# A change to a kernel

A Trainium2 kernel in raw Bass. Each change is traced through the code before it is run; then its result is given, and at the end why.

## The inputs

From the reference program:

~~~python
D_MODEL = 1024
BATCH = 1
SEQ = 512
DEPTH = 1
DEC_BATCH = 8
DEC_SEQ = 4
PAST_LEN = 4096
PAGE_SIZE = 128
RET_HEADS = 4
RET_DK = 128
RET_DV = 128
GLA_HEADS = 4
GLA_DK = 64
GLA_DV = 128
GLA_GATE_RANK = 16
GLA_GATE_TAU = 16.0
D_FF = 2816
CONV_WIDTH = 3
CHUNK = 64
ROPE_BASE = 10000.0
EPS = 1e-6
SPLIT_SIZES = (RET_HEADS * RET_DK, RET_HEADS * RET_DK, RET_HEADS * RET_DV, RET_HEADS * RET_DV,
               GLA_HEADS * GLA_DK, GLA_HEADS * GLA_DK, GLA_HEADS * GLA_DV, GLA_HEADS * GLA_DV,
               GLA_GATE_RANK, D_MODEL, D_MODEL)
D_IN = (2 * RET_HEADS * RET_DK + 2 * RET_HEADS * RET_DV + 2 * GLA_HEADS * GLA_DK
        + 2 * GLA_HEADS * GLA_DV + GLA_GATE_RANK + 2 * D_MODEL)
kernel_name = 'hybrid_retention_gla_convffn_step'
_drawn_inputs = setup_inputs
def setup_inputs(seed: int = 0) -> dict:
    key = jax.random.key(seed)
    ks = jax.random.split(key, 24)
    f32 = jnp.float32
    def nrm(k, shape, scale):
        return jax.random.normal(k, shape, f32) * scale
    def gain(k, shape):
        return 1.0 + 0.02 * jax.random.normal(k, shape, f32)
    return {
        'x_prompt': nrm(ks[0], (BATCH, SEQ, D_MODEL), 1.0),
        'x_sample': nrm(ks[1], (DEC_BATCH, DEC_SEQ, D_MODEL), 1.0),
        'state_ret': nrm(ks[2], (DEPTH, DEC_BATCH, RET_HEADS, RET_DK, RET_DV), 0.3),
        'state_gla': nrm(ks[3], (DEPTH, DEC_BATCH, GLA_HEADS, GLA_DK, GLA_DV), 0.3),
        'cache_conv': nrm(ks[4], (DEPTH, DEC_BATCH, CONV_WIDTH - 1, D_FF), 1.0),
        'ln1': gain(ks[5], (DEPTH, D_MODEL)),
        'w_in': nrm(ks[6], (DEPTH, D_MODEL, D_IN), D_MODEL ** -0.5),
        'w_gate_up': nrm(ks[7], (DEPTH, GLA_GATE_RANK, GLA_HEADS * GLA_DK), GLA_GATE_RANK ** -0.5),
        'b_gate_up': nrm(ks[8], (DEPTH, GLA_HEADS * GLA_DK), 0.1),
        'g_ret': gain(ks[9], (DEPTH, RET_HEADS * RET_DV)),
        'g_gla': gain(ks[10], (DEPTH, GLA_HEADS * GLA_DV)),
        'w_ret_out': nrm(ks[11], (DEPTH, RET_HEADS * RET_DV, D_MODEL), (RET_HEADS * RET_DV) ** -0.5),
        'w_gla_out': nrm(ks[12], (DEPTH, GLA_HEADS * GLA_DV, D_MODEL), (GLA_HEADS * GLA_DV) ** -0.5),
        'w_o': nrm(ks[13], (DEPTH, D_MODEL, D_MODEL), D_MODEL ** -0.5),
        'ln2': gain(ks[14], (DEPTH, D_MODEL)),
        'w_up': nrm(ks[15], (DEPTH, D_MODEL, 2 * D_FF), D_MODEL ** -0.5),
        'conv_w': nrm(ks[16], (DEPTH, CONV_WIDTH, D_FF), CONV_WIDTH ** -0.5),
        'conv_b': nrm(ks[17], (DEPTH, D_FF), 0.02),
        'w_down': nrm(ks[18], (DEPTH, D_FF, D_MODEL), D_FF ** -0.5),
        'ln_f': gain(ks[19], (D_MODEL,)),
    }
def setup_inputs(seed=0):
    import zlib
    import numpy as np
    out = dict(_drawn_inputs(seed))
    spreads = {}
    factors = {'g_ret': 8.0, 'g_gla': 8.0, 'ln2': 2.74, 'conv_b': 5.473, 'ln_f': 2.84}
    for name, (base, spread) in spreads.items():
        noise = np.random.default_rng([zlib.crc32(name.encode()), seed]).standard_normal(out[name].shape)
        drawn = base * np.exp(spread * noise) if base else spread * noise
        out[name] = __import__('jax').numpy.asarray(drawn.astype(out[name].dtype))
    for name, factor in factors.items():
        out[name] = (out[name] * factor).astype(out[name].dtype)
    return out
~~~

## The kernel

This version passes the check below. Parts that the changes do not touch are left out, as marked.

~~~python
from contextlib import ExitStack
import numpy as np
import concourse.bass as bass
from concourse import mybir
F32 = mybir.dt.float32
F32R = mybir.dt.float32r
U32 = mybir.dt.uint32
ALU = mybir.AluOpType
ACT = mybir.ActivationFunctionType
P = 128
D_MODEL, SEQ, DEC_BATCH, DEC_SEQ, PAST_LEN = 1024, 512, 8, 4, 4096
HEADS, RET_DK, DV, GLA_DK, RANK = 4, 128, 128, 64, 16
D_FF, CONV_WIDTH, CHUNK, EPS = 2816, 3, 64, 1e-6
NS = DEC_BATCH * DEC_SEQ
NT = SEQ + NS
HALF = NT // 2
NJ = SEQ // P
NC = SEQ // CHUNK
KD = D_MODEL // P
KF = D_FF // P
UC = 256
# ... lines 22 to 24 left out
MG = MR + D_MODEL
HEAD_UNITS = [("gq", GQ), ("gk", GK), ("ga", GA), ("gv", GV), ("gv", GV + UC), ("rq", RQ), ("rq", RQ + UC),
              ("rk", RK), ("rk", RK + UC), ("rv", RV), ("rv", RV + UC), ("gg", GG), ("gg", GG + UC),
              ("rg", RG), ("rg", RG + UC)]
U_GA = 2
U_GATE = len(HEAD_UNITS)
GATES = [("gate", 0, 0), ("gate", 1, 0), ("out", None, 0)]
for _q in range(1, 4):
    GATES += [("four", 0, _q), ("three", 0, _q), ("four", 1, _q), ("three", 1, _q), ("out", None, _q)]
U_BLOCK = U_GATE + 3
U_WO = U_GATE + len(GATES)
# ... lines 36 to 44 stand in the diff
PARTS = 7 * MD
V_LN1, V_LN2, V_LNF, V_GRET, V_GGLA, V_CW, V_CB = 0, 8, 16, 24, 28, 32, 32 + 3 * KF
NV = V_CB + KF
C1_ID, C1_ONE, C1_EPS, C1_N = 0, 128, 256, 264
C2_DS, C2_QD, C2_TL, C2_TLS, C2_BM, C2_U, C2_U4, C2_N = 0, 128, 256, 260, 264, 272, 400, 432
def constants():
    f = np.float32
    c1 = np.zeros((P, C1_N), f)
    c1[:, C1_ID:C1_ID + P] = np.eye(P)
    c1[:, C1_ONE:C1_ONE + P] = 1.0
    c1[:, C1_EPS] = EPS
# ... lines 56 to 59 left out
    same = (s[:, None] // DEC_SEQ == s[None, :] // DEC_SEQ) & (s[:, None] <= s[None, :])
# ... lines 61 to 98 left out
    after = {
        (1, 0): [("vec",)], (1, 1): [("cache",)], (2, 1): [("sc",)], (3, 0): [("z",), ("zs",), ("la",)], (3, 1): [("v", 0)],
        (4, 0): [("v", 1)], (4, 1): [("b", 0), ("v", 2), ("ex", 0), ("ws", 0), ("ws", 1)],
        (5, 0): [("v", 3)], (5, 1): [("kt", 0), ("ws", 2), ("gs", 0), ("rope", 0)],
        (6, 0): [("gu", 0), ("gt", 0), ("rope", 1)], (6, 1): [("go", 0), ("gx", 0), ("rope", 2)],
        (7, 0): [("b", 1), ("gw", 1), ("rope", 3)], (7, 1): [("ex", 1), ("rope", 4)],
# ... lines 105 to 127 left out
    order = [("n1",), ("split", 1)]
# ... lines 129 to 145 left out
def build(nc, A, O):
# ... lines 147 to 153 left out
    UB = KD * UC * 4
    raw = [at(f"raw{s}", [P, KD, UC], UB * s) for s in range(2)]
    whi = [at(f"whi{s}", [P, KD, UC], UB * (2 + s), F32R) for s in range(2)]
    wlo = [at(f"wlo{s}", [P, KD, UC], UB * (4 + s), F32R) for s in range(2)]
    o = 6 * UB
    resid = at("resid", [P, KD, NT], o)
    a0 = o + KD * T
    nhi = at("nhi", [P, KD, NT], a0, F32R)
    nlo = at("nlo", [P, KD, NT], a0 + KD * T, F32R)
    y_nat = at("y_nat", [P, NJ, D_MODEL], 0)
# ... lines 164 to 170 stand in the diff
    tail_nat = at("tail_nat", [P, 8 * P], a0 + 5 * AB)
    y_smp = at("y_smp", [NS, D_MODEL], a0 + 5 * AB)
    assert a0 + 5 * AB + D_MODEL * 4 + T <= a0 + 2 * KD * T
    o = a0 + 2 * KD * T
    c1 = at("c1", [P, C1_N], o)
    vecs = at("vecs", [P, NV], o + C1_N * 4)
    o += (C1_N + NV) * 4
    rstd = at("rstd", [P, NT], o)
    rstd_col = at("rstd_col", [P, 8], o)
    R = o + T
# ... lines 181 to 195 left out
    cache = at("cache", [2 * DEC_BATCH, D_FF], C + (NJ + 1) * D_MODEL * 4)
# ... lines 197 to 270 left out
    BB = KH * HALF * 4
    bhi = [at(f"bhi{s}", [P, KH, HALF], R + KF * T + 2 * s * BB, F32R) for s in range(2)]
    blo = [at(f"blo{s}", [P, KH, HALF], R + KF * T + (2 * s + 1) * BB, F32R) for s in range(2)]
    TB = R + KF * T + 2 * BB
    HB = HALF * 4
    usum, ulow = ([[(at(f"{n}{i}", [P, 4, HALF], TB + 4 * i * HB, dt), 4)] for i in range(4)]
                  for n, dt in (("usum", F32), ("ulow", F32R)))
    uhigh = [[(at("uhigh0", [P, 4, HALF], TB + 16 * HB, F32R), 4)],
# ... lines 279 to 282 left out
    v_sums = nc.dram_tensor("v_sums", [P, len(UP_BLOCKS), 4, 4 * P], F32).ap()
    first.append(at("first2", [P, KH, P], R + KF * T + 3 * BB))
    w_sums = nc.dram_tensor("w_sums", [4, P, MD, KH, P], F32).ap()
# ... lines 286 to 321 left out
    landed = [sem(f"landed{s}") for s in range(2)]
    hi_ready, lo_ready = sem("hi_ready"), sem("lo_ready")
    hi0_part, lo0_part = sem("hi0_part"), sem("lo0_part")
    filled = [sem(f"filled{j}") for j in range(2)]
# ... lines 326 to 372 left out
    HALVES = (slice(0, HALF), slice(HALF, NT))
    PAIR = (slice(0, GLA_DK), slice(GLA_DK, P))
    LOWER, UPPER = slice(0, KH), slice(KH, KF)
    PIECES = (slice(0, 4), slice(4, 8), slice(8, KH))
    B_OF = ((LOWER, HALVES[1]), (LOWER, HALVES[1]), (LOWER, HALVES[0]), (LOWER, HALVES[1]),
            (UPPER, HALVES[1]), (UPPER, HALVES[0]), (UPPER, HALVES[1]))
    T_UP = KH + KH // 2 + 1
# ... lines 380 to 383 left out
    def b_piece(p, i):
        ks, t = B_OF[p]
        return slice(ks.start + PIECES[i].start, ks.start + PIECES[i].stop), t
# ... lines 387 to 394 left out
    def w_block(kh, mh, m):
        return W_DOWN[:, KH * kh:KH * (kh + 1), P * (MD * mh + m):P * (MD * mh + m + 1)]
    def source(u):
        if u < 3:
            return first[u], (first2_in, 16)
# ... lines 400 to 406 left out
    FW = [n + 10 for n in F0]
    FU = [n + 4 for n in FW]
    FD = [n + KF - len(UP_BLOCKS) for n in FU]
# ... lines 410 to 413 left out
    def gate_kind(u):
        return GATES[u - U_GATE][0] if U_GATE <= u < U_WO else UPS[u - U_UP][0] if U_UP <= u < U_DOWN else None
    PIECED = [u for u in range(U_BLOCK, U_DOWN) if u < U_WO or gate_kind(u) in ("four", "three")
              or gate_kind(u) and gate_kind(u - 2) == "four"]
    def pieces(u):
        return (slice(0, 512), slice(512, 1536)) if gate_kind(u) == "three" else (slice(0, 1024), slice(1024, 2048))
    def first_piece(u):
        return PIECED.index(u) + 1
    def blocks(g, q):
        n = 2 * (q - 1) + g
        return 7 * n, n
# ... lines 425 to 430 stand in the diff
        if kind == "out":
            return filled[1], F0[1] + outs(q) + 2
        if kind in ("u", "v"):
            return filled[1], up_fills(1, q) + (1 if kind == "u" else 2)
# ... lines 435 to 443 stand in the diff
        if i in UP_BLOCKS:
            return block_scaled, 2 * up_block(i) + j + 1
        return drained[j], up_fills(j, i) + 2
    def tile(pieces_of, k):
        for t, n in pieces_of:
            if k < n:
                return t[:, k, :]
            k -= n
    W_UP = A["w_up"][0].rearrange("(k p) n -> p k n", p=P)
    def v_block(kh, mh, i):
# ... lines 454 to 460 stand in the diff
        return W_IN[:, 4 * kh:4 * kh + 4, c:c + 3 * UC].rearrange("p k (q c) -> p q k c", c=UC)[:, :, :, P * mh:P * (mh + 1)]
    def gate_sum(g, i):
        return g_sums[:, g, :, i].rearrange("p q (k c) -> p q k c", c=P)
    def aux_wait_filled(eng, name):
        k = USE[name]
        eng.wait_ge(aux_filled[k % 2], k // 2 + 1)
    def aux_wait_drained(eng, name):
        k = USE[name]
        eng.wait_ge(aux_drained[k % 2], k // 2 + 1)
    def aux_take(eng, name):
# ... lines 471 to 492 left out
    def _(sp):
        sp.dma_start(c1[:, :], A["c1"]).then_inc(c1_in, 16)
        sp.dma_start(x_smp[:, :], A["x_sample"].rearrange("b t d -> (b t) d")).then_inc(x_in[NJ], 16)
        xp = A["x_prompt"][0].rearrange("(j p) d -> p j d", p=P)
        w_in = A["w_in"][0].rearrange("(k p) n -> p k n", p=P)
        for c in range(NJ):
            f = slice(2 * P * c, 2 * P * (c + 1))
            sp.dma_start(x_nat[:, :, f], xp[:, :, f]).then_inc(x_in[c], 16)
            sp.dma_start(raw[0][:, 2 * c:2 * c + 2, :], w_in[:, 2 * c:2 * c + 2, HEAD_UNITS[0][1]:HEAD_UNITS[0][1] + UC]
                         ).then_inc(w0_in[c], 16)
        w_o = A["w_o"][0].rearrange("(k p) n -> p k n", p=P)
        w_up = A["w_up"][0].rearrange("(k p) n -> p k n", p=P)
# ... lines 505 to 507 left out
        def load(s, free, first, second, n1=4, n2=4):
            if free is not None:
                if not isinstance(free, int):
                    free = sp.snap(free)
                sp.wait_ge(lo_ready, free)
            sp.dma_start(raw[s][:, 0:n1, :], first).then_inc(landed[s], 16)
            sp.dma_start(raw[s][:, n1:n1 + n2, :], second).then_inc(landed[s], 16)
        def cols(w, c):
            return w[:, 0:4, bass.ds(c, UC)], w[:, 4:8, bass.ds(c, UC)]
        begun = [(i, m) for i in (S_3, S_1, S_4) for m in range(MD)]
        def begin_sums(n):
            for i, m in begun[2 * n:2 * n + 2]:
                sp.dma_start(w_sums[i, :, m], w_block(*{S_1: (0, 1), S_3: (0, 0), S_4: (1, 0)}[i], m)).then_inc(sum_begun[i], 16)
        gs_copies = [(G_3, (0, 0)), (G_1, (0, 1)), (G_4, (1, 0))]
        for u, (_, c) in enumerate(HEAD_UNITS[1:], 1):
            if 3 <= u < 9:
                i, block = gs_copies[(u - 3) // 2]
                g = (u - 3) % 2
                for q in range(3):
# ... lines 527 to 533 stand in the diff
                for k in (0, 4):
                    sp.dma_start(raw[u % 2][:, k:k + 4, 0:RANK], w_in[:, k:k + 4, GA:GA + RANK]).then_inc(landed[u % 2], 16)
                continue
            load(u % 2, u - 1 if u >= 2 else None, *cols(w_in, c))
        def block_load(u, kind, w, c, sums):
            to = flat(raw[u % 2])
            sp.wait_ge(lo_ready, u - 1)
            if kind == "four":
                sp.dma_start(to[:, 0:512].rearrange("p (k c) -> p k c", c=P), w[:, 0:4, c:c + P]).then_inc(landed[u % 2], 16)
                sp.dma_start(to[:, 512:2048], sums[:, 0:3].rearrange("p i c -> p (i c)")).then_inc(landed[u % 2], 16)
            else:
                sp.dma_start(to[:, 0:512], sums[:, G_4]).then_inc(landed[u % 2], 16)
                sp.dma_start(to[:, 512:1536].rearrange("p (k c) -> p k c", c=UC), w[:, 4:8, c:c + UC]
                             ).then_inc(landed[u % 2], 16)
        for n, (kind, g, q) in enumerate(GATES):
            u = U_GATE + n
            c = UC * q
# ... lines 551 to 553 left out
            if kind == "out":
                load(u % 2, u - 1, w_ret[:, :, c:c + UC], w_gla[:, :, c:c + UC])
                continue
            c += (MR, MG)[g]
            if u == U_BLOCK:
                for i in (G_1, G_2, G_3):
                    sp.wait_ge(gs_done[i], 16 * 6)
            elif u == U_BLOCK + 1:
                sp.wait_ge(gs_done[G_4], 16 * 6)
            block_load(u, kind, w_in, c, g_sums[:, g, q - 1])
        for n in range(4):
            load((U_WO + n) % 2, U_WO + n - 1, *cols(w_o, UC * n))
            if n % 2 == 1:
                begin_sums(n // 2)
        for n, (kind, i) in enumerate(UPS):
            u = U_UP + n
# ... lines 570 to 586 stand in the diff
            i = (u - 3) % RING
            if u - 3 >= RING:
                sp.wait_ge(lo_ready, U_DOWN + u - RING + 1)
            if isinstance(A_OF[p], int):
                sp.wait_ge(sum_done[A_OF[p]], 16 * MD)
                w = w_sums[A_OF[p], :, m]
            else:
                w = w_block(*A_OF[p], m)
            sp.dma_start(ring[i][:, :, :], w).then_inc(ring_in[i], 16)
        for j in range(2):
            sp.wait_ge(filled[j], FD[j])
        for u in range(3, 3 + RING):
            ring_load(u)
        for i in range(3):
            aux_wait_drained(sp, ("tail", i))
            c, r = slice(8 * P * i, min(8 * P * (i + 1), D_FF)), 32 * i
            n = c.stop - c.start
            sp.dma_start(O[6][0, 0][:, c], tail_nat[r:r + 2, 0:n]).then_inc(conv_out, 16)
            sp.dma_start(O[7][0].rearrange("b r d -> (b r) d")[:, c], tail_nat[r + 2:r + 18, 0:n]).then_inc(conv_out, 16)
# ... lines 606 to 608 left out
        for j in range(NJ - 1):
            sp.wait_ge(y_done, j + 1)
            sp.dma_start(yp[:, j, :], y_nat[:, j, :]).then_inc(y_out, 16)
        sp.wait_ge(y_done, NJ)
        sp.dma_start(O[1].rearrange("b t d -> (b t) d"), y_smp[:, :]).then_inc(y_out, 16)
        sp.wait_ge(conv_out, 96)
        sp.wait_ge(y_out, 16 * NJ)
    @block.gpsimd
    def _(pool):
# ... lines 618 to 643 left out
        for off, name, n in ((V_LN1, "ln1", KD), (V_LN2, "ln2", KD), (V_GRET, "g_ret", HEADS), (V_GGLA, "g_gla", HEADS),
# ... lines 645 to 744 left out
                    pool.dma_start(s0r[h % 2][:, :, :], A["state_ret"][0, :, h + 2].rearrange("b c v -> c b v")
                                   ).then_inc(s0r_in[h % 2], 16)
            elif s[0] == "rp":
                aux_wait_drained(pool, s)
                pool.dma_start(O[2][0, 0, s[1]], rst[:, :]).then_inc(rst_out, 16)
        def v_weight_sum(n, begun, added):
            pool.wait_ge(vs_begun[n], begun)
            for i in UP_BLOCKS:
                pool.dma_start(v_sum(n, i), added(i), accum_op=ALU.add).then_inc(vs_done[n], 16)
        all_sums = 16 * len(UP_BLOCKS)
# ... lines 755 to 761 stand in the diff
        pool.wait_ge(vs_done[G_2], all_sums)
        v_weight_sum(G_4, all_sums, lambda i: v_sum(G_2, i))
        def weight_sum(i, ms, add):
            pool.wait_ge(sum_begun[i], 16 * MD)
            for m in ms:
                w = w_sums[add, :, m] if isinstance(add, int) else w_block(*add, m)
                pool.dma_start(w_sums[i, :, m], w, accum_op=ALU.add).then_inc(sum_done[i], 16)
        def up_pair(i):
            for j in range(2):
                t = i * 2 + j
# ... lines 772 to 809 left out
    def _(act):
# ... lines 811 to 813 left out
        def hi(u, s, landed_count, slot_free=None):
            act.wait_ge(landed[s], landed_count - (32 if s == 0 else 0))
            if slot_free is not None:
                act.wait_ge(*slot_free)
            c = RANK if u == U_GA else UC
            run(whi[s][:, :, 0:c], raw[s][:, :, 0:c], ACT.Copy, hi_ready)
# ... lines 820 to 833 left out
        for s in ORDER:
            k = s[0]
            if k == "split":
                u = s[1]
                hi(u, u % 2, 32 * (u // 2 + 1), (filled[1], fills(1, u - 2)) if u >= 2 else None)
            elif k == "n1":
                aux_wait_drained(act, "ln1")
                aux_wait_drained(act, ("x", NJ))
                for c in range(NJ):
                    f, ks = 2 * c, slice(2 * c, 2 * c + 2)
# ... lines 844 to 848 left out
                    run(whi[0][:, ks, :], raw[0][:, ks, :], ACT.Copy, hi0_part if c < NJ - 1 else hi_ready)
# ... lines 850 to 860 left out
            elif k == "mt" and s[1] < 2:
                _, u, j = s
                act.wait_ge(filled[j], fills(j, u))
# ... lines 864 to 957 left out
        def next_hi(u):
            v, s = u + 2, u % 2
            if v not in PIECED:
                hi(v, s, 32 * (v // 2 + 1), weights_free(u))
                return
            act.wait_ge(landed[s], 32 * (v // 2 + 1) - (32 if s == 0 else 0))
            act.wait_ge(*weights_free(u))
            for c, ready in zip(pieces(v), (ghi_part, hi_ready)):
                run(flat(whi[s])[:, c], flat(raw[s])[:, c], ACT.Copy, ready)
# ... lines 967 to 972 left out
        def t_high(sums, highs, i):
            sign = (1.0, -1.0, 1.0, -1.0)[i]
            act.wait_ge(t_made, 4 if sums is tsum else 8)
            k = 0
            for n, (t, count) in enumerate(highs[i]):
                if len(sums[i]) > 1:
                    parts = [(t[:, 0:3, :], sums[i][0][0][:, :, :]), (t[:, 3:4, :], sums[i][1][0][:, :, :])]
                else:
                    parts = [(t[:, :, :], sums[i][0][0][:, k:k + count, :])]
                k += count
                for m, (out, in_) in enumerate(parts):
                    ins = act.activation(out, in_, ACT.Copy, scale=sign)
                    if n == len(highs[i]) - 1 and m == len(parts) - 1:
                        ins.then_inc(t_hi, 1)
                    else:
                        st.did(ins)
        for k in range(4):
            run(tile(tsum[0], k), resid[:, k, HALVES[1]], ACT.Copy, t_first, scale=vec(V_LN1 + k))
        for n, (kind, g, q) in enumerate(GATES):
            u = U_GATE + n
            if kind == "gate":
                if g == 1:
                    act.wait_ge(drained[0], F0[0] + 2)
                    sigmoid(1, 0, 1.0)
                    t_high(tsum, thigh, 0)
                    t_high(tsum, thigh, 1)
                    act.wait_ge(drained[1], F0[1] + 2)
                    sigmoid(1, 1, 1.0)
                    next_hi(u)
                    continue
                for j in range(2):
                    if j == 1:
                        next_hi(u)
                    act.wait_ge(drained[j], F0[j] + 1)
                    sigmoid(0, j, 1.0)
            elif kind == "out":
                for j in range(2):
                    if j == 1:
                        next_hi(u)
# ... lines 1012 to 1015 left out
                    if q == 0 and j == 0:
                        act.wait_ge(filled[1], F0[1] + 2)
                        t_high(tsum, thigh, 2)
                        t_high(tsum, thigh, 3)
            elif kind == "four":
# ... lines 1021 to 1033 left out
                next_hi(u)
            else:
                next_hi(u)
                for j in range(2) if g else ():
                    act.wait_ge(block_scaled, 4 * (q - 1) + 3 + j)
                    sigmoid(1, j, 1.0 - 2 * j)
        for n in range(4):
            u = U_WO + n
            for j in range(2):
                f = 2 * n + j
                act.wait_ge(drained[j], FW[j] + n + 1)
                run(nhi[:, f, :], resid[:, f, :], ACT.Copy, n_hi, scale=vec(V_LN2 + f))
                square(f, hsq)
# ... lines 1047 to 1054 stand in the diff
                t = i * 2 + j
                if j == 1 and i in UP_BLOCKS:
                    keep(gact[:, 2 * i, HALVES[0]], ax, b, 0)
                act.wait_ge(drained[j], up_fills(j, i) + 1)
                act.wait_ge(ext_prev, t + 1)
                if j == 1:
                    act.wait_ge(gelu_done, t)
                run(cb[:, 0:CONV], ext[:, 0:CONV], ACT.Identity, cb_first, scale=vec(V_CW + t), bias=vec(V_CB + t))
                if j == 1:
                    next_hi(x)
                if j == 1 and i in UP_BLOCKS:
                    keep(gact[:, 2 * i + 1, HALVES[1]], ax, b, 1)
                act.wait_ge(conv_done, t + 2)
                if i > 0:
# ... lines 1069 to 1077 stand in the diff
                next_hi(x + 1)
# ... lines 1079 to 1087 stand in the diff
            b = 2 * (USE[("tail", i)] % 2)
            run(tail_nat[32 * i:32 * i + 18, 0:P * n], ax[0:18, b:b + 2, :].rearrange("p a b -> p (a b)")[:, 0:P * n],
                ACT.Copy, drained_sem(("tail", i)))
        def high_part(u):
            w, there = source(u)
            act.wait_ge(*there)
            act.wait_ge(part_done, u - 1)
            run(dhi[(U_DOWN + u) % 2][:, :, :], w[:, :, :], ACT.Copy, hi_ready)
        def high_piece(p, i):
            if sums_for(p, i):
                act.wait_ge(t_ready, sums_for(p, i))
# ... lines 1099 to 1115 left out
        def y_rows(f):
            c = slice(P * f, P * (f + 1))
# ... lines 1118 to 1121 left out
        for u in range(PARTS):
# ... lines 1123 to 1139 left out
            if u == 21:
                act.wait_ge(lo_ready, U_DOWN + 22)
# ... lines 1142 to 1178 left out
    def _(dve):
        st = Steps(dve, dve_step)
        def lo(u, s, count):
            dve.wait_ge(hi_ready, count)
            if u == U_GA:
                dve.tensor_tensor(whi[s][:, :, RANK:2 * RANK], raw[s][:, :, 0:RANK], whi[s][:, :, 0:RANK].bitcast(F32),
                                  ALU.subtract).then_inc(lo_ready, 1)
                return
            dve.tensor_tensor(wlo[s][:, :, :], raw[s][:, :, :], whi[s][:, :, :].bitcast(F32), ALU.subtract
                              ).then_inc(lo_ready, 1)
        def scaled(out, j, count):
            dve.wait_ge(filled[j], count)
# ... lines 1191 to 1195 left out
        def add_square(out, places, first):
            n = adds[0]
            dve.wait_ge(sq_done, n + 1)
            if first:
# ... lines 1200 to 1209 left out
        for s in ORDER:
            k = s[0]
            if k == "split":
                lo(s[1], s[1] % 2, s[1] + 1)
            elif k == "n1":
                aux_wait_drained(dve, "ln1")
                aux_wait_drained(dve, ("x", NJ))
                for c in range(NJ):
                    f, ks = 2 * c, slice(2 * c, 2 * c + 2)
# ... lines 1219 to 1224 left out
                    dve.tensor_tensor(wlo[0][:, ks, :], raw[0][:, ks, :], whi[0][:, ks, :].bitcast(F32), ALU.subtract
# ... lines 1226 to 1247 left out
            elif k == "mt" and s[1] >= 2:
                _, u, j = s
                kind, n = HEAD_UNITS[u][0], fills(j, u)
                if kind == "ga":
                    dve.wait_ge(ones_row, 1)
                    dve.wait_ge(filled[1], n)
# ... lines 1254 to 1282 left out
            elif k == "ex":
# ... lines 1284 to 1305 left out
                for h in range(2):
                    r = slice(GLA_DK * h, GLA_DK * (h + 1))
# ... lines 1308 to 1341 left out
            elif k == "gw":
                h = s[1]
                r = slice(GLA_DK * (h % 2), GLA_DK * (h % 2) + GLA_DK)
# ... lines 1345 to 1426 left out
        def next_lo(u):
            v, s = u + 2, u % 2
            if v not in PIECED:
                lo(v, s, v + 1)
                return
            for i, c in enumerate(pieces(v)):
                dve.wait_ge(*((hi_ready, v + 1) if i else (ghi_part, first_piece(v))))
                dve.tensor_tensor(flat(wlo[s])[:, c], flat(raw[s])[:, c], flat(whi[s])[:, c].bitcast(F32), ALU.subtract
                                  ).then_inc(lo_ready if i else glo_part, 1)
        def make_sums(sums, gain, k):
            x0, z0, z1 = resid[:, k, HALVES[0]], resid[:, 4 + k, HALVES[0]], resid[:, 4 + k, HALVES[1]]
            lx, lz = vec(gain + k), vec(gain + 4 + k)
            a, b, c, d = (tile(t, k) for t in sums)
            dve.wait_ge(t_first, (0 if sums is tsum else 4) + k + 1)
            st.did(dve.scalar_tensor_tensor(c, z1, lz, a, op0=ALU.mult, op1=ALU.subtract))
            st.wait()
            st.did(dve.scalar_tensor_tensor(a, x0, lx, a, op0=ALU.mult, op1=ALU.subtract))
            st.did(dve.scalar_tensor_tensor(b, x0, lx, c, op0=ALU.mult, op1=ALU.add))
            st.wait()
            dve.scalar_tensor_tensor(d, z0, lz, b, op0=ALU.mult, op1=ALU.subtract).then_inc(t_made, 1)
        def t_low(sums, lows, highs, i):
            sign = (1.0, -1.0, 1.0, -1.0)[i]
            dve.wait_ge(t_hi, (0 if sums is tsum else 4) + i + 1)
            cuts = sorted({0, 4, *(p[0][1] for p in (lows[i], highs[i]) if len(p) > 1)})
            for k0, k1 in zip(cuts, cuts[1:]):
                def part(pieces_of):
                    k = 0
                    for t, n in pieces_of:
                        if k <= k0 < k + n:
                            return t[:, k0 - k:k1 - k, :]
                        k += n
                ins = dve.scalar_tensor_tensor(part(lows[i]), part(sums[i]), sign, part(highs[i]).bitcast(F32),
                                               op0=ALU.mult, op1=ALU.subtract)
                if k1 == 4:
                    ins.then_inc(t_lo, 1)
                else:
                    st.did(ins)
        def block(g, bank):
            return (ax, mm)[g][:, bank, 0:HALF]
        for n, (kind, g, q) in enumerate(GATES):
            u = U_GATE + n
            if kind == "gate":
                for j in range(2):
                    scaled(gsig[:, 2 * g + j, :], j, F0[j] + g + 1)
                    if g == 1 and j == 0:
                        make_sums(tsum, V_LN1, 2)
                        make_sums(tsum, V_LN1, 3)
                if g == 0:
                    for i in range(2):
                        dve.wait_ge(s0r_out[i], 32)
                    make_sums(tsum, V_LN1, 0)
                    make_sums(tsum, V_LN1, 1)
                    next_lo(u)
                else:
                    t_low(tsum, tlow, thigh, 0)
                    t_low(tsum, tlow, thigh, 1)
            elif kind == "out":
                for j in range(2):
                    m = 2 * q + j
                    for b in range(2):
                        dve.wait_ge(gate_done, 4 * q + 3 + j)
                        dve.wait_ge(filled[b], F0[b] + outs(q) + 1 + j)
                        if b == 0:
                            dve.wait_ge(*((m_lo, m) if j else (lo_ready, u + 1)))
                        if q == 0 and b == 1 and j == 0:
                            next_lo(u - 1)
# ... lines 1493 to 1499 left out
                    if q == 0 and j == 0:
                        t_low(tsum, tlow, thigh, 2)
                next_lo(u)
                if q == 0:
                    t_low(tsum, tlow, thigh, 3)
            elif kind == "four":
# ... lines 1506 to 1513 left out
                next_lo(u)
            else:
# ... lines 1516 to 1528 left out
                next_lo(u)
        for n in range(4):
            u = U_WO + n
            for j in range(2):
                f = 2 * n + j
                dve.wait_ge(filled[j], FW[j] + n + 1)
                dve.tensor_tensor(halves(resid[:, f, :]), slot(j), halves(resid[:, f, :]), ALU.add).then_inc(drained[j], 1)
                dve.wait_ge(n_hi, KD + f + 1)
                dve.wait_ge(drained[j], FW[j] + n + 1)
                dve.scalar_tensor_tensor(nlo[:, f, :], resid[:, f, :], vec(V_LN2 + f), nhi[:, f, :].bitcast(F32),
                                         op0=ALU.mult, op1=ALU.subtract).then_inc(n_lo, 1)
# ... lines 1540 to 1546 stand in the diff
        for i in range(2):
            dve.wait_ge(s0r_out[i], 32)
        def third(low, up):
            dve.tensor_tensor(low, up, low, ALU.subtract).then_inc(t_ready, 1)
        def up_pair(i):
            x, blocked, b = up_unit(i), i in UP_BLOCKS, up_block(i)
            out = gact[:, 2 * i, :], gact[:, 2 * i + 1, :]
            for j in range(2):
                t = i * 2 + j
                dve.wait_ge(conv_done, t + 1)
                dve.wait_ge(ext_prev, t + 1)
                dve.wait_ge(filled[j], up_fills(j, i) + 1)
                st.did(dve.tensor_tensor(ext[:, 2:2 + HALF], mm[:, 2 * j, 0:HALF], rstd[:, 0:HALF], ALU.mult))
                st.did(dve.tensor_tensor(ext[:, 2 + HALF:2 + SEQ], mm[:, 2 * j + 1, 0:SEQ - HALF], rstd[:, HALF:SEQ],
                                         ALU.mult))
                dve.tensor_tensor(seqs[:, :, 2:2 + DEC_SEQ],
                                  mm[:, 2 * j + 1, SEQ - HALF:HALF].rearrange("p (b t) -> p b t", t=DEC_SEQ),
# ... lines 1564 to 1569 stand in the diff
                st.wait()
# ... lines 1571 to 1577 stand in the diff
                st.did(dve.tensor_tensor(out[1][:, HALVES[1]], out[1][:, HALVES[1]], u_sum[:, :], ALU.add))
                st.wait()
                dve.wait_ge(block_done, 7 * b + 4)
                dve.tensor_tensor(out[1][:, HALVES[1]], block(0, 3), out[1][:, HALVES[1]], ALU.add).then_inc(block_added, 1)
                dve.wait_ge(block_done, 7 * b + 5)
                dve.tensor_tensor(out[0][:, HALVES[1]], block(0, 1), u_sum[:, :], ALU.add).then_inc(block_added, 1)
                next_lo(x + 1)
                dve.wait_ge(block_done, 7 * b + 6)
                dve.tensor_tensor(out[0][:, HALVES[0]], block(0, 2), out[0][:, HALVES[0]], ALU.add).then_inc(block_added, 1)
            for j in range(2):
                t = i * 2 + j
                dve.wait_ge(gl_scaled, t + 1)
                if not blocked:
                    dve.wait_ge(filled[j], up_fills(j, i) + 2)
# ... lines 1592 to 1599 left out
                    dve.scalar_tensor_tensor(out[1], out[1], -1.0, gl[1][:, :], op0=ALU.mult, op1=ALU.mult
                                             ).then_inc(block_scaled, 1)
                if j == 0:
                    dve.wait_ge(*gact_made(0, i))
                    dve.wait_ge(b_hi, i + 1)
                    dve.tensor_tensor(blo[0][:, i, :], gact[:, i, HALVES[1]], bhi[0][:, i, :].bitcast(F32), ALU.subtract
                                      ).then_inc(b_lo, 1)
                    dve.tensor_tensor(gact[:, i, HALVES[1]], gact[:, i, HALVES[0]], gact[:, i, HALVES[1]], ALU.subtract
                                      ).then_inc(t_ready, 1)
                    if i > KH // 2:
                        dve.wait_ge(*gact_made(1, i - 1))
# ... lines 1611 to 1623 stand in the diff
        third(gact[:, KH - 1, HALVES[0]], gact[:, KF - 1, HALVES[0]])
        def add_part(u):
            p, m = divmod(u, MD)
            dve.wait_ge(part_done, u + 1)
            if u > 0:
                dve.wait_ge(part_added, u)
            b = (mm, ax, ax, mm, ax, mm, mm)[p][:, m, 0:HALF]
            r1, r2 = resid[:, m, :], resid[:, MD + m, :]
            h0, h1 = HALVES
            if p in (0, 4):
# ... lines 1634 to 1646 left out
        def low_part(u):
            w, _ = source(u)
            s = (U_DOWN + u) % 2
            dve.wait_ge(hi_ready, U_DOWN + u + 1)
            dve.tensor_tensor(dlo[s][:, :, :], w[:, :, :], dhi[s][:, :, :].bitcast(F32), ALU.subtract).then_inc(lo_ready, 1)
        def low_piece(p, i):
            if p == 1:
                dve.wait_ge(lo_ready, U_DOWN + 3)
            dve.wait_ge(b_hi, KH + 3 * (p - 1) + i + 1)
# ... lines 1656 to 1658 left out
        def combine(p, i, a, b, op):
            c = PIECES[i]
            if p == 3:
                dve.wait_ge(b_lo, KH + i + 1)
            elif i == 0:
                dve.wait_ge(b_lo, KH + 12)
# ... lines 1665 to 1716 left out
    def _(pe):
        def product(j, s, jj, ks, xh, xl, first=True, last=True, ready=None, banks=(0, 1)):
            for n, (kw, kx) in enumerate(ks):
                if ready:
                    ready(kx)
                c = slice(P * jj, P * (jj + 1))
                wh, wl = whi[s][:, kw, c], wlo[s][:, kw, c]
                for m, (w, x) in enumerate(((wh, xh), (wh, xl), (wl, xh))):
                    for a in banks:
                        ins = pe.matmul(mm[:, 2 * j + a, 0:HALF], w, x[:, kx, HALF * a:HALF * (a + 1)],
                                        start=first and n == 0 and m == 0, stop=last and n == len(ks) - 1 and m == 2)
# ... lines 1728 to 1781 left out
        def first_unit(c):
            for k in (2 * c, 2 * c + 1):
# ... lines 1784 to 1786 left out
                for j in range(2):
                    ins = product(j, 0, j, [(k, k)], nhi, nlo, first=k == 0, last=k == KD - 1)
                    if k == KD - 1:
                        ins.then_inc(filled[j], 1)
# ... lines 1791 to 1797 left out
        def sample_states(h, sequences):
            for b in sequences:
                t = slice(DEC_SEQ * b, DEC_SEQ * (b + 1))
                small(bank(("ro", h), 1)[:, t], s0r[h % 2][:, b, :], rqs[:, t], start=False, stop=b == DEC_BATCH - 1)
        k_done = 0
        for s in ORDER:
            k = s[0]
            if k in ("mt", "mh"):
# ... lines 1806 to 1813 left out
                if k == "mh":
                    product(j, u % 2, j, every[k_done:s[3]], nhi, nlo, first=k_done == 0, last=False)
                    k_done = s[3]
                    continue
                ins = gate_product() if kind == "ga" else product(j, u % 2, j, every[k_done:], nhi, nlo, first=k_done == 0)
                ins.then_inc(filled[j], 1)
# ... lines 1820 to 1859 left out
            elif k == "gs":
# ... lines 1861 to 1863 left out
                for j in range(NJ):
                    c = slice(P * j, P * (j + 1))
# ... lines 1866 to 1873 left out
            elif k == "gu":
# ... lines 1875 to 1879 left out
                for h in (2 * p, 2 * p + 1):
                    o = slice(GLA_DK * (h % 2), GLA_DK * (h % 2) + GLA_DK)
                    for c in range(NC):
                        t = slice(CHUNK * (c % 2), CHUNK * (c % 2) + CHUNK)
# ... lines 1884 to 1886 left out
            elif k == "go":
# ... lines 1888 to 1896 left out
                for c in range(1, NC):
                    t = slice(CHUNK * c, CHUNK * (c + 1))
# ... lines 1899 to 1901 left out
            elif k in ("gx", "gy"):
# ... lines 1903 to 1914 left out
                for b in range(4) if k == "gx" else range(4, DEC_BATCH):
                    t = slice(DEC_SEQ * b, DEC_SEQ * (b + 1))
# ... lines 1917 to 1938 left out
            elif k == "rs":
                h = s[1]
                aux_take(pe, s)
                for j in range(NJ):
                    c = slice(P * j, P * (j + 1))
# ... lines 1944 to 1972 left out
        def block_product(u, b, bank_of, product, first, step, xh, xl):
# ... lines 1974 to 1987 left out
            for k in range(4):
                c = slice(first + step * k, first + step * k + P)
# ... lines 1990 to 1997 left out
        def four(u, b, bank_of, highs, lows, t_before):
# ... lines 1999 to 2005 left out
        def three(u, b, bank_of, highs, lows, t_before):
# ... lines 2007 to 2009 left out
            block_product(u, b, bank_of, 5, 512, UC, *part_of_n(4, HALVES[0]))
            pe.wait_ge(t_lo, t_before + 4)
            block_product(u, b, bank_of, 6, 512 + P, UC, of(highs[3]), of(lows[3]))
        for n, (kind, g, q) in enumerate(GATES):
            u = U_GATE + n
            if kind == "gate":
                pe.wait_ge(lo_ready, u + 1)
                for j in range(2):
                    pe.wait_ge(drained[j], F0[j] + g)
                    product(j, u % 2, j, every, nhi, nlo).then_inc(filled[j], 1)
            elif kind == "out":
                for j in range(2):
                    for b in range(2):
# ... lines 2023 to 2032 left out
                        product(b, u % 2, j, every[4 * b:4 * b + 4], yhi, ylo).then_inc(filled[b], 1)
            elif kind == "four":
# ... lines 2035 to 2040 left out
                four(u, blocks(g, q)[1], (ax, mm)[g], thigh, tlow, 0)
            else:
                three(u, blocks(g, q)[1], (ax, mm)[g], thigh, tlow, 0)
        with pe.Fori(0, 2) as it:
            for n in range(2):
                u = U_WO + n
                pe.wait_ge(lo_ready, it * 2 + (u + 1))
                for j in range(2):
                    pe.wait_ge(drained[j], it * 2 + (FW[j] + n))
                    ready = (lambda kx: pe.wait_ge(m_lo, kx + 1)) if n == 0 and j == 0 else None
                    product(j, u % 2, j, every, mhi, mlo, ready=ready).then_inc(filled[j], 1)
# ... lines 2052 to 2056 left out
        for n, (kind, i) in enumerate(UPS):
            u = U_UP + n
            if kind in ("u", "v"):
                for j in range(2):
                    pe.wait_ge(drained[j], up_fills(j, i) + (kind == "v"))
                    if u in PIECED and j == 0:
                        pe.wait_ge(glo_part, first_piece(u))
                        product(j, u % 2, j, every[0:4], nhi, nlo, last=False)
                        pe.wait_ge(lo_ready, u + 1)
                        ins = product(j, u % 2, j, every[4:8], nhi, nlo, first=False)
                    else:
                        pe.wait_ge(lo_ready, u + 1)
# ... lines 2069 to 2075 stand in the diff
                three(u, up_block(i), ax, uhigh, ulow, 4)
        def part(u):
            p, m = divmod(u, MD)
            s = (U_DOWN + u) % 2
            pe.wait_ge(lo_ready, U_DOWN + u + 1)
            if m == 0:
                pe.wait_ge(b_lo, KH + 3 * p)
            if p == 0:
                pe.wait_ge(drained[m // 2], FD[m // 2])
            elif p == 1:
# ... lines 2086 to 2090 left out
            for k in range(KH):
                wh, wl, xh, xl = dhi[s][:, k, :], dlo[s][:, k, :], bhi[p % 2][:, k, :], blo[p % 2][:, k, :]
                for n, (w, x) in enumerate(((wh, xh), (wh, xl), (wl, xh))):
                    ins = pe.matmul(b, w, x, start=k == 0 and n == 0 and p != 3, stop=k == KH - 1 and n == 2,
# ... lines 2095 to 2125 left out
        for u in range(PARTS):
            part(u)
            if u == 0:
                pe.wait_ge(ext_saved, KF)
                pe.wait_ge(block_kept, 3 * (6 + len(UP_BLOCKS)))
                pe.wait_ge(block_added, 4 * (6 + len(UP_BLOCKS)))
# ... lines 2132 to 2159 left out
INPUTS = ["x_prompt", "x_sample", "state_ret", "state_gla", "cache_conv", "ln1", "w_in", "w_gate_up", "b_gate_up",
          "g_ret", "g_gla", "w_ret_out", "w_gla_out", "w_o", "ln2", "w_up", "conv_w", "conv_b", "w_down", "ln_f"]
OUTPUTS = [(1, SEQ, D_MODEL), (DEC_BATCH, DEC_SEQ, D_MODEL), (1, 1, HEADS, RET_DK, DV), (1, DEC_BATCH, HEADS, RET_DK, DV),
           (1, 1, HEADS, GLA_DK, DV), (1, DEC_BATCH, HEADS, GLA_DK, DV), (1, 1, CONV_WIDTH - 1, D_FF),
           (1, DEC_BATCH, CONV_WIDTH - 1, D_FF)]
# ... lines 2165 to 2177 left out
~~~

## The check

Each version is built for the chip and then run in the instruction-level simulator with its race detector on. The run must end, and the outputs must be finite and agree with the reference within bounds. A version can fail by a data race, a semaphore race, a deadlock, NaN or inf, wrong values, a read of memory that it has not written, or a refusal by the build. The simulator fills memory that was never written with NaN and refuses most reads of bytes that still belong to an earlier tile.

## Change 1, to the kernel above

~~~diff
--- before.py
+++ after.py
@@ -36,9 +36,9 @@
 U_UP = U_WO + 4
 UPS = []
 for _i in range(KF // 2):
-    UPS += [("u", _i)] + ([("four", _i), ("three", _i)] if 1 <= _i <= 8 else [("v", _i)])
+    UPS += [("u", _i)] + ([("four", _i), ("three", _i)] if _i <= 8 else [("v", _i)])
 U_DOWN = U_UP + len(UPS)
-UP_BLOCKS = range(1, 9)
+UP_BLOCKS = range(9)
 KH = KF // 2
 MD = 4
 RING = 5
@@ -164,7 +164,7 @@
     AB = KH * P * 4
     def part_of(t):
         return t[:, :, :].rearrange("p k c -> p (k c)")[:, 0:KH * P].rearrange("p (k c) -> p k c", c=P)
-    first = [part_of(raw[1]), part_of(raw[0])]
+    first = [part_of(raw[(U_DOWN + m) % 2]) for m in range(2)]
     ring = [at(f"ring{i}", [P, KH, P], a0 + i * AB) for i in range(RING)]
     dhi = [part_of(t) for t in whi]
     dlo = [part_of(t) for t in wlo]
@@ -425,6 +425,8 @@
     def outs(q):
         return 2 if q == 0 else 2 + 2 * q
     def weights_free(u):
+        if U_WO <= u < U_UP:
+            return filled[1], FW[1] + u - U_WO + 1
         kind, *g, q = GATES[u - U_GATE] if u < U_WO else UPS[u - U_UP]
         if kind == "gate":
             return filled[1], F0[1] + g[0] + 1
@@ -435,9 +437,9 @@
         n = blocks(g[0], q)[0] if g else 7 * up_block(q)
         return block_done, n + (4 if kind == "four" else 7)
     def up_fills(j, i):
-        return FU[j] + 2 * i - min(max(i - 1, 0), len(UP_BLOCKS))
+        return FU[j] + 2 * i - min(i, len(UP_BLOCKS))
     def up_block(i):
-        return 6 + i - 1
+        return 6 + i
     def up_unit(i):
         return U_UP + UPS.index(("u", i))
     def gact_made(j, i):
@@ -454,7 +456,7 @@
         c = D_FF + UC * i + P * mh
         return W_UP[:, 4 * kh:4 * kh + 4, c:c + P]
     def v_sum(n, i):
-        return v_sums[:, i - 1, n].rearrange("p (k c) -> p k c", c=P)
+        return v_sums[:, i, n].rearrange("p (k c) -> p k c", c=P)
     W_IN = A["w_in"][0].rearrange("(k p) n -> p k n", p=P)
     def gate_blocks(g, kh, mh):
         c = (MR, MG)[g] + UC
@@ -527,7 +529,7 @@
                     sp.dma_start(gate_sum(g, i)[:, q], gate_blocks(g, *block)[:, q]).then_inc(gs_begun[i], 16)
             if u >= 9:
                 i, block = gs_copies[(u - 9) // 2]
-                for n in range(1 + 4 * ((u - 9) % 2), 5 + 4 * ((u - 9) % 2)):
+                for n in range(5 * ((u - 9) % 2), 5 + 4 * ((u - 9) % 2)):
                     sp.dma_start(v_sum(i, n), v_block(*block, n)).then_inc(vs_begun[i], 16)
             if c == GA:
                 sp.wait_ge(lo_ready, u - 1)
@@ -570,17 +572,17 @@
             if kind in ("u", "v"):
                 load(u % 2, u - 1, *cols(w_up, UC * i + (D_FF if kind == "v" else 0)))
             else:
-                if i == 1:
+                if i == 0:
                     for k in (G_1, G_2, G_3) if kind == "four" else (G_4,):
                         sp.wait_ge(vs_done[k], 16 * len(UP_BLOCKS))
-                block_load(u, kind, w_up, D_FF + UC * i, v_sums[:, i - 1])
+                block_load(u, kind, w_up, D_FF + UC * i, v_sums[:, i])
             if kind == "u" and i < 4:
                 begin_sums(2 + i)
         for m in range(2):
             w = w_block(0, 0, m)
             sp.wait_ge(lo_ready, U_DOWN - 1 + m)
-            sp.dma_start(first[m][:, 0:6, :], w[:, 0:6, :]).then_inc(landed[1 - m], 16)
-            sp.dma_start(first[m][:, 6:KH, :], w[:, 6:KH, :]).then_inc(landed[1 - m], 16)
+            sp.dma_start(first[m][:, 0:6, :], w[:, 0:6, :]).then_inc(landed[(U_DOWN + m) % 2], 16)
+            sp.dma_start(first[m][:, 6:KH, :], w[:, 6:KH, :]).then_inc(landed[(U_DOWN + m) % 2], 16)
         sp.dma_start(first[2][:, :, :], w_block(0, 0, 2)).then_inc(first2_in, 16)
         def ring_load(u):
             p, m = divmod(u, MD)
@@ -755,7 +757,7 @@
         v_weight_sum(G_3, all_sums, lambda i: v_block(0, 1, i))
         v_weight_sum(G_1, all_sums, lambda i: v_block(1, 1, i))
         pool.wait_ge(vs_done[G_3], all_sums)
-        for h in (slice(0, 4), slice(4, 8)):
+        for h in (slice(0, 5), slice(5, 9)):
             pool.dma_start(v_sums[:, h, G_2], v_sums[:, h, G_3]).then_inc(vs_begun[G_2], 16)
         pool.wait_ge(m_lo, KD)
         v_weight_sum(G_2, 32, lambda i: v_block(1, 1, i))
@@ -1047,8 +1049,10 @@
                 if f == 4:
                     for k in range(4):
                         run(tile(usum[0], k), resid[:, k, HALVES[1]], ACT.Copy, t_first, scale=vec(V_LN2 + k))
-            hi(u + 2, u % 2, 32 * (u // 2 + 2), (filled[1], FW[1] + n + 1))
+            next_hi(u)
         root("rstd2", D_MODEL)
+        for i in range(4):
+            t_high(usum, uhigh, i)
         for i in range(KF // 2):
             x, b = up_unit(i), up_block(i)
             for j in range(2):
@@ -1069,9 +1073,6 @@
                     act.wait_ge(*gact_made(j, i - 1))
                 st.did(act.activation(gl[j][:, 0:SEQ], cb[:, 0:SEQ], ACT.Gelu))
                 run(gl[j][:, SEQ:NT].rearrange("p (b t) -> p b t", t=DEC_SEQ), conv_seqs, ACT.Gelu, gelu_done)
-                if i == 0 and j == 1:
-                    t_high(usum, uhigh, 0)
-                    t_high(usum, uhigh, 1)
             if i in UP_BLOCKS:
                 act.wait_ge(block_added, 4 * b)
                 keep(u_sum[:, :], ax, b, 2)
@@ -1079,9 +1080,6 @@
             act.wait_ge(*gact_made(0, i))
             run(bhi[0][:, i, :], gact[:, i, HALVES[1]], ACT.Copy, b_hi)
             next_hi(x + (2 if i in UP_BLOCKS else 1))
-            if i == 0:
-                t_high(usum, uhigh, 2)
-                t_high(usum, uhigh, 3)
         def tail_rows(i):
             aux_wait_filled(act, ("tail", i))
             n = min(8, KF - 8 * i)
@@ -1540,7 +1538,9 @@
                 add_square(acc, hsq, f == 0)
                 if f >= 5:
                     make_sums(usum, V_LN2, f - 5)
-            lo(u + 2, u % 2, u + 3)
+            if n == 3:
+                make_sums(usum, V_LN2, 3)
+            next_lo(u)
         inverse(rstd[:, :], "rstd2", rstd_ready)
         dve.memset(ext[:, 0:2], 0.0).then_inc(conv_done, 1)
         dve.wait_ge(rstd_ready, 2)
@@ -1564,6 +1564,8 @@
                                   rstd[:, SEQ:NT].rearrange("p (b t) -> p b t", t=DEC_SEQ), ALU.mult
                                   ).then_inc(drained[j], 1)
                 dve.wait_ge(drained[j], up_fills(j, i) + 1)
+                if i == 0:
+                    t_low(usum, ulow, uhigh, 3 * j)
                 dve.wait_ge(cb_first, t + 1)
                 st.did(dve.scalar_tensor_tensor(cb[:, 0:CONV], ext[:, 1:1 + CONV], vec(V_CW + KF + t),
                                                 cb[:, 0:CONV], op0=ALU.mult, op1=ALU.add))
@@ -1571,7 +1573,8 @@
                 dve.scalar_tensor_tensor(cb[:, 0:CONV], ext[:, 2:2 + CONV], vec(V_CW + 2 * KF + t),
                                          cb[:, 0:CONV], op0=ALU.mult, op1=ALU.add).then_inc(conv_done, 1)
                 if i == 0 and j == 0:
-                    make_sums(usum, V_LN2, 3)
+                    t_low(usum, ulow, uhigh, 1)
+                    t_low(usum, ulow, uhigh, 2)
             next_lo(x)
             if blocked:
                 dve.wait_ge(block_kept, 3 * b + 3)
@@ -1611,13 +1614,7 @@
                         dve.wait_ge(t_ready, i * 2 - KH // 2)
                         k = i * 2 - KH - 1
                         third(gact[:, k:k + 2, HALVES[0]], gact[:, i * 2 - 1:i * 2 + 1, HALVES[0]])
-                if i == 0 and j == 0:
-                    t_low(usum, ulow, uhigh, 0)
-                    t_low(usum, ulow, uhigh, 1)
             next_lo(x + (2 if blocked else 1))
-            if i == 0:
-                t_low(usum, ulow, uhigh, 2)
-                t_low(usum, ulow, uhigh, 3)
         for i in range(KF // 2):
             up_pair(i)
         dve.wait_ge(drained[1], FD[1])
@@ -2069,7 +2066,7 @@
                         ins = product(j, u % 2, j, every, nhi, nlo, ready=up_first if n == 0 and j == 0 else None)
                     ins.then_inc(filled[j], 1)
             elif kind == "four":
-                if i == 1:
+                if i == 0:
                     aux_wait_drained(pe, "rstd2")
                 four(u, up_block(i), ax, uhigh, ulow, 4)
             else:
~~~

### Trace

1. The diff in order:
 - `UPS` and `UP_BLOCKS`: pair 0 becomes blocked.
 - `first` and the two `landed` increments take the parity of `U_DOWN`.
 - `weights_free` gains the w_o units.
 - `up_fills`, `up_block` and `v_sum` are re-indexed.
 - SP copies 9 `v_sums` blocks per sum and waits `vs_done` at i = 0.
 - Pool's copy to G_2 is cut 0:5, 5:9.
 - ACT: `next_hi(u)` in the w_o loop, and all four `t_high(usum, ...)` after `root("rstd2")`.
 - DVE: `make_sums(usum, V_LN2, 3)` at n == 3, `next_lo(u)`, and the four `t_low` moved earlier in pair 0.
 - PE: the `rstd2` drain wait moves to i == 0.

2. Unit numbers. `U_GATE` = 15 and `GATES` has 3 + 3*5 = 18 entries, so `U_WO` = 33 and `U_UP` = 37. `UPS` has 9*3 + 2*2 = 31 entries, so `U_DOWN` = 68 (it was 67). Old `first` = raw[1], raw[0] fits 67; the new one is raw[0], raw[1]. `dhi[(U_DOWN + u) % 2]` follows the same parity.

3. Do the landed counts hold? Unit 68 has s = 0 and waits 32*35 - 32 = 1088. Even units 2..68 are 34 units at 32 each, 1088. Unit 69 waits 32*35 = 1120, and odd units 1..69 are 35, 1120. SP waits `lo_ready` 67 and 68 before reloading, which means units 66 and 67 are split. The counts agree.

4. `first[2]` starts at TB + 11 HB and covers parts of `ulow[2]`, `ulow[3]` and a little of `uhigh0`. Can PE still read them? SP has passed `lo_ready` 68, so unit 67 is split. That needed its slot freed by unit 65 (v of pair 9), while the last reader of `ulow` is unit 63. PE issues its matmuls in order, so unit 63 is finished.

5. Fill counts. `up_fills(j, 0)` = FU, `up_fills(j, 1)` = FU + 1, `up_fills(j, 9)` = FU + 9, and pair 10 starts at FU + 11. FD = FU + 22 - 9 = FU + 13: nine blocked pairs give one fill and two give two. Blocks: gates use b = 0..5, and pair 0 has b = 6. `weights_free` gives `block_done` 42 + 4 and 42 + 7. `block_scaled` for pair 0 is 13 and 14, just after the gates' 12. Pair 8 has b = 14. All continue without a gap.

6. `v_sums`. For u = 9, `range(0, 5)`; for u = 10, `range(5, 9)`: nine copies per sum, 144 increments, equal to `all_sums`. The DRAM tensor's dimension is 9, and `v_sum(n, 8)` is inside it. The copies 0:5 and 5:9 give `vs_begun[G_2]` 32 and cover all nine. Each Pool accumulation waits for its base copy; the added v blocks begin at column D_FF + P for i = 0. SP waits the full 144 of G_1..G_3 before unit 38 and of G_4 before unit 39. The Trainium skill's DMA page says only the full count means that data landed; each wait is on the full total.

7. Can that SP wait deadlock? Pool's G_2 sum needs `m_lo` KD, which comes from the gates, before w_o finishes. SP issues unit 37 and its `begin_sums(2)` first. The printed Pool sum code needs nothing from pair 0.

8. Pieced units. 38, 39 and 40 join `PIECED`: 40 through `gate_kind(38) == "four"`. 37 stays whole, since `gate_kind(35)` is None. Fifteen gate units 18..32 precede, so `first_piece(38)` = 16. In the w_o loop u = 33..36 gives v = 35..38. For 35, 36 and 37 `next_hi` calls the old `hi` with the same numbers. For 38 ACT increments `ghi_part`, then `hi_ready`; DVE waits 16, then `hi_ready` 39, and gives `glo_part`, then `lo_ready`. `weights_free(36)` = filled[1], FW[1] + 4, so PE has finished unit 36 before `whi[0]` is overwritten. At the end, 64 is pieced and 65 is not, on all three engines alike.

9. `make_sums(usum, V_LN2, 3)` reads resid rows 3 and 7. Is row 7 complete? At f = 7 DVE writes it with `.then_inc(drained[j], 1)` and then runs `dve.wait_ge(drained[j], FW[j] + n + 1)`. The VectorE page warns that DRAIN does not make a read after write safe, but this wait does. ACT's `t_first` 8 covers usum[0] row 3. Calls k = 0, 1, 2 came at f = 5, 6, 7, so `t_made` reaches 8 in row order. Inside, `st.wait()` separates the dependent instructions.

10. The `t_high` calls wait `t_made` 8, which DVE gives before its `inverse` for rstd2; no cycle there. The outputs are `uhigh`, now written before pair 0 rather than during it. Might an older tenant still be read there? `root("rstd2")` follows the w_o work, and DVE already waited `s0r_out` 32 in the gate phase, so the later repeat of that wait adds nothing. The lines placing the other `uhigh` pieces and the PE lines filling rstd2 are left out, so this overlap cannot be fully closed.

11. `t_low`: does ulow[i], at the same address as usum[i], overwrite something unread? It waits `t_hi` 4 + i + 1, and ACT increments that on its last read of usum[i]. The order is 0 at j = 0, then 1 and 2 after `conv_done`, then 3 at j = 1. `t_lo` thus rises 5, 6, 7, 8 in index order, as `pe.wait_ge(t_lo, t_before + 4)` expects.

12. Circular wait in pair 0? ACT at j = 1 first does `keep(..., ax, b, 0)`, needing a block of unit 38. PE gets there after unit 37's two products and the rstd2 drain, and to the later blocks after `t_lo` values. DVE gives 0, 1 and 2 without ACT's j = 1 work. Even if a block needed 3, that `t_low` stands before `dve.wait_ge(cb_first, t + 1)`; ahead of it are `filled[1]`, `conv_done` 2 and `ext_prev` 2. ACT then issues `cb_first`, then `next_hi(37)` for unit 39, whose load needs `lo_ready` 38, given long before. It then takes block 1. DVE's `next_lo(37)` has its high part. `next_hi(38)` waits `block_done` 46 and frees DVE's `next_lo(38)`. No cycle appears.

13. The early drain wait on PE guards ax before its first up block, b = 6; it moved with the first block. ACT's third keep waits `block_added` 24, six gate blocks at 4. The new early writes to gact rows 0 and 1 follow `block_done`, hence the w_o reads on PE, and follow DVE's j = 0 conv work, hence its s0r waits.

14. Weighing: every printed count and parity continues, and the new waits form no cycle. Values use the same block formula as pairs 1 to 8, with weights from v column block 0. The riskiest new access is ACT's early write of `uhigh`, ordered by `root("rstd2")` and `t_made` 8 but with unseen neighbours. The forecast is a pass.

Verdict before the run: it passes the check (chance of passing: 77 in 100).

### Result

The version passed the check.

## Why change 1 passed

A near version failed with a data race:

~~~text
RaceCondition: Single-core race (core 0)
WRITE(raw1_50) without proper synchronization with prior op WRITE(raw1_50) that updates landed1 to 1072, but this WRITE only waited on landed1 >= 1056. Both are SDMA packets (numbered per (queue, engine) ring, over the whole run, in the order their producers registered them): prior is packets on HWDGE queue of SP (qSPDynamicHW) engines 0,1,2,3,4,5,6,7,8,9,10,11,12,13,14,15 (#199 on engine 0); current is packets on HWDGE queue of SP (qSPDynamicHW) engines 0,1,2,3,4,5,6,7,8,9,10,11,12,13,14,15 (#201 on engine 0): same ring (engine 0), but no packet from #199 up to (not including) #201 carries DM [cut]
[cut]
~~~

From that version to this one:

~~~diff
--- before.py
+++ after.py
@@ -165,5 +165,5 @@
     def part_of(t):
         return t[:, :, :].rearrange("p k c -> p (k c)")[:, 0:KH * P].rearrange("p (k c) -> p k c", c=P)
-    first = [part_of(raw[1]), part_of(raw[0])]
+    first = [part_of(raw[(U_DOWN + m) % 2]) for m in range(2)]
     ring = [at(f"ring{i}", [P, KH, P], a0 + i * AB) for i in range(RING)]
     dhi = [part_of(t) for t in whi]
@@ -582,6 +582,6 @@
             w = w_block(0, 0, m)
             sp.wait_ge(lo_ready, U_DOWN - 1 + m)
-            sp.dma_start(first[m][:, 0:6, :], w[:, 0:6, :]).then_inc(landed[1 - m], 16)
-            sp.dma_start(first[m][:, 6:KH, :], w[:, 6:KH, :]).then_inc(landed[1 - m], 16)
+            sp.dma_start(first[m][:, 0:6, :], w[:, 0:6, :]).then_inc(landed[(U_DOWN + m) % 2], 16)
+            sp.dma_start(first[m][:, 6:KH, :], w[:, 6:KH, :]).then_inc(landed[(U_DOWN + m) % 2], 16)
         sp.dma_start(first[2][:, :, :], w_block(0, 0, 2)).then_inc(first2_in, 16)
         def ring_load(u):
~~~

The easiest place to break was the parity of the first two w_down blocks. `UPS` grows from 30 to 31 entries, so `U_DOWN` moves from 67 to 68. `sp.wait_ge(lo_ready, U_DOWN - 1 + m)` gives 67 for m = 0, which shows only that unit 66, in `raw[0]`, is split. `first[0]` = `raw[(U_DOWN + m) % 2]` is now `raw[0]`, and m = 1 waits 68 and takes `raw[1]`, freed by unit 67. The `landed` index follows.

The near version kept `first = [part_of(raw[1]), part_of(raw[0])]`. Its m = 0 load therefore wrote `raw[1]` while unit 67's load could be in flight. Odd units 1 to 65 give `landed1` 33 * 32 = 1056, and unit 67's first DMA makes 1072. These are the message's two values; it names raw1_50, so the pair is likely unit 67's first DMA and the first piece of `first[0]`. In the kernel before the change the fixed slots matched the waits: m = 0 waits 66, covering unit 65 in `raw[1]`, and m = 1 waits 67, covering unit 66 in `raw[0]`.

The deciding rule is in the message and on the DMA page: one ring does not order two writes; a wait on the full count does.

The trace in hindsight. The forecast was right. Step 3 decided it: "units 66 and 67 are split", with 1088 and 1120 matching 34 and 35 loads of 32; step 2 supplied `U_DOWN` = 68. Step 10 rested partly on left-out lines (other `uhigh` pieces, the PE lines around rstd2), as did step 12 for the `t_lo` waits inside `four` and step 13 for what shares memory with `gact`. The pass settles in the simulator the doubt about older data under `uhigh` and the circular wait in pair 0; neither is shown on a chip (not run).

To carry over. When a change adds or removes a unit in a two-slot load pipeline, recompute the parity of every later unit and check that hard-coded slots and semaphores still match the slot that the wait frees.
